# A change to a kernel

A Trainium2 kernel in Tile for eight cores. Each change is traced through the code before it is run; then its result is given, and at the end why.

## The inputs

From the reference program:

~~~python
D_MODEL = 1024
BATCH = 1
SEQ = 512
DEPTH = 1
N_HEADS = 8
HEAD_DIM = 64
ATTN_WIDTH = N_HEADS * HEAD_DIM
MOBA_BLOCK = 256
MOBA_TOPK = 3
Q_BLOCK = 128
POOL_WINDOWS = (2, 4, 8, 16)
N_POOL_GROUPS = 4
POOL_WIDTH = D_MODEL // 2
POOL_GROUP = POOL_WIDTH // N_POOL_GROUPS
N_BUCKETS = 32
MAX_DISTANCE = 128
D_FF = 2816
CONV_WIDTH = 3
N_BRANCHES = 2
ALPHA = (2.0 * DEPTH) ** 0.25
BETA = (8.0 * DEPTH) ** -0.25
LN_EPS = 1e-5
IN_COLS = 3 * ATTN_WIDTH + POOL_WIDTH + N_BRANCHES * D_MODEL
NEG = -1e30
kernel_name = "hybrid_moba_pool_gated_deepnorm"
_drawn_inputs = setup_float32
def setup_float32(seed: int = 0) -> dict:
    key = jax.random.key(0)
    ks = jax.random.split(key, 20)
    f32 = jnp.float32
    nrm = lambda k, shape, s: jax.random.normal(k, shape, f32) * s
    x = jax.random.normal(ks[0], (BATCH, SEQ, D_MODEL), f32)
    w_in = nrm(ks[1], (DEPTH, D_MODEL, IN_COLS), D_MODEL ** -0.5)
    col_scale = jnp.ones((IN_COLS,), f32).at[2 * ATTN_WIDTH:3 * ATTN_WIDTH].set(BETA)
    w_in = w_in * col_scale
    rel_bias = nrm(ks[2], (N_HEADS, N_BUCKETS), 0.5)
    w_pool_group = nrm(ks[3], (DEPTH, N_POOL_GROUPS, POOL_GROUP, POOL_GROUP), POOL_GROUP ** -0.5)
    pool_scale = 1.0 + nrm(ks[4], (DEPTH, POOL_WIDTH), 0.02)
    w_branch_attn = nrm(ks[5], (DEPTH, ATTN_WIDTH, D_MODEL), ATTN_WIDTH ** -0.5 * BETA)
    w_branch_pool = nrm(ks[6], (DEPTH, POOL_WIDTH, D_MODEL), POOL_WIDTH ** -0.5 * BETA)
    w_out = nrm(ks[7], (DEPTH, D_MODEL, D_MODEL), D_MODEL ** -0.5 * BETA)
    ln1_g = 1.0 + nrm(ks[8], (DEPTH, D_MODEL), 0.02)
    ln1_b = nrm(ks[9], (DEPTH, D_MODEL), 0.02)
    w_ffn_in = nrm(ks[10], (DEPTH, D_MODEL, 2 * D_FF), D_MODEL ** -0.5)
    conv_w = nrm(ks[11], (DEPTH, CONV_WIDTH, D_FF), CONV_WIDTH ** -0.5)
    conv_b = nrm(ks[12], (DEPTH, D_FF), 0.01)
    w_ffn_out = nrm(ks[13], (DEPTH, D_FF, D_MODEL), D_FF ** -0.5 * BETA)
    ln2_g = 1.0 + nrm(ks[14], (DEPTH, D_MODEL), 0.02)
    ln2_b = nrm(ks[15], (DEPTH, D_MODEL), 0.02)
    return {"x": x, "w_in": w_in, "rel_bias": rel_bias, "w_pool_group": w_pool_group,
            "pool_scale": pool_scale, "w_branch_attn": w_branch_attn, "w_branch_pool": w_branch_pool,
            "w_out": w_out, "ln1_g": ln1_g, "ln1_b": ln1_b, "w_ffn_in": w_ffn_in,
            "conv_w": conv_w, "conv_b": conv_b, "w_ffn_out": w_ffn_out,
            "ln2_g": ln2_g, "ln2_b": ln2_b}
def setup_float32(seed=0):
    import zlib
    import numpy as np
    out = dict(_drawn_inputs(seed))
    spreads = {}
    factors = {'rel_bias': 8.0,
     'pool_scale': 25.232,
     'w_branch_attn': 3.195,
     'ln1_g': 2.857,
     'ln1_b': 2.706,
     'conv_b': 22.808,
     'ln2_g': 8.253,
     'ln2_b': 8.231}
    for name, (base, spread) in spreads.items():
        noise = np.random.default_rng([zlib.crc32(name.encode()), seed]).standard_normal(out[name].shape)
        drawn = base * np.exp(spread * noise) if base else spread * noise
        out[name] = __import__('jax').numpy.asarray(drawn.astype(out[name].dtype))
    for name, factor in factors.items():
        out[name] = (out[name] * factor).astype(out[name].dtype)
    return out
def setup_inputs():
    return {k: jnp.asarray(v).astype(jnp.bfloat16) for k, v in setup_float32(0).items()}
~~~

## The kernel

This version passes the check below.

~~~python
import math
import ml_dtypes
import numpy as np
import concourse.bass as bass
from concourse import mybir
BF = mybir.dt.bfloat16
F32 = mybir.dt.float32
ACT = mybir.ActivationFunctionType
ALU = mybir.AluOpType
AX = mybir.AxisListType
bf16 = ml_dtypes.bfloat16
S, D, H, HD = 512, 1024, 8, 64
FF = 2816
FC = FF // 8
NB = FC // 16
ALPHA = 2.0 ** 0.25
EPS = 1e-5
NF = 639
A_HI = float(np.asarray(ALPHA, dtype=bf16))
A_LO = float(np.asarray(ALPHA - A_HI, dtype=bf16))
def input_shard_spec():
    chip = ("core_a", "core_b", "hbm")
    return {"rel_bias": (chip, None), "w_branch_attn": (None, None, chip)}
def _bucket_table():
    n = np.arange(0, 512)
    nf = np.maximum(n, 1).astype(np.float32)
    large = 16 + (np.log(nf / np.float32(16)) / np.float32(math.log(8.0)) * np.float32(16)).astype(np.int32)
    large = np.minimum(large, 31)
    return np.where(n < 16, n, large)
def _consts():
    eye = np.eye(128, dtype=np.float32)
    ident = np.concatenate([eye, eye[::-1]], axis=1).astype(bf16)
    bk = _bucket_table()
    oh = np.zeros((33, NF), np.float32)
    for i in range(NF):
        d = 511 - i
        if d < 0:
            oh[32, i] = 1
        else:
            oh[bk[d], i] = 1
    band = np.zeros((8, 128, 304), np.float32)
    k = np.arange(128)[:, None]
    j = np.arange(144)[None, :]
    for c in range(8):
        w = (2, 4, 8, 16)[c // 2]
        m = ((j - k >= 0) & (j - k < w)).astype(np.float32)
        dg = (j == k).astype(np.float32)
        first = m / np.minimum(j + 1, w) - dg
        fhi = first.astype(bf16).astype(np.float32)
        band[c, :, 0:144] = m / w - dg
        band[c, :, 144:288] = fhi
        band[c, :, 288:304] = (first - fhi)[:, :16]
    return ident, oh.astype(bf16), band.astype(bf16)
def kernel(tc, ins, outs):
    nc = tc.nc
    out = outs[0]
    ident_np, oneh_np, band_np = _consts()
    c_ident = nc.inline_tensor(ident_np, name="c_ident")
    c_oneh = nc.inline_tensor(oneh_np, name="c_oneh")
    c_band = nc.inline_tensor(band_np, name="c_band")
    x, w_in = ins["x"], ins["w_in"]
    fscr = nc.dram_tensor("fscr", [NF + 1], BF)
    PSUM = bass.MemoryType.PSUM
    with (
        nc.allow_non_contiguous_dma(reason="small loads"),
        tc.tile_pool(name="w", bufs=1) as wp,
        tc.tile_pool(name="ps", bufs=8, space=PSUM) as pp,
    ):
        ctr = [0]
        def T(shape, dt=BF, name=None):
            ctr[0] += 1
            nm = name or f"t{ctr[0]}"
            return wp.tile(list(shape), dt, name=nm, tag=nm)
        def PS(shape=(128, 512), dt=F32):
            ctr[0] += 1
            return pp.tile(list(shape), dt, name=f"ps{ctr[0]}", tag="ps")
        def after(load, ev):
            tc.add_manual_dep(load.ins, ev.ins.name,
                              mybir.DependencyInfo(mybir.DependencyClass.Sync, mybir.DependencyReason.DATA),
                              reason="keep the DMA queues free for the exchange")
        def after(load, ev):
            tc.add_manual_dep(load.ins, ev.ins.name,
                              mybir.DependencyInfo(mybir.DependencyClass.Sync, mybir.DependencyReason.DATA),
                              reason="keep the DMA queues free for the exchange")
        nt = (8, 8, 6)
        mm = nc.tensor.matmul
        pid = nc.sync.partition_id()
        xs = [T([128, D], name=f"x{i}") for i in range(4)]
        ident = T([128, 256], name="ident")
        alph = T([128, 256], name="alph")
        oneh = T([33, NF], name="oneh")
        rb = T([33, 1], name="rb")
        frow = T([1, NF + 1], name="frow")
        hank = T([128, 512], name="hank")
        wq = T([128, 8, 4, 64], name="wq")
        wg = T([128, 2, 8, 128], name="wg")
        band = T([128, 304], name="band")
        xo = T([128, 512], name="xo")
        wpg = T([128, 4, 128], name="wpg")
        psc4 = T([4, 128], name="psc4")
        wbp = T([128, 4, 128], name="wbp")
        wba = T([128, 4, 128], name="wba")
        wo = T([128, 8, D], name="wo")
        lnp = T([2, 4, 512], name="lnp")
        cw4 = T([4, FC], name="cw4")
        wfi = T([128, 2, 8, FC], name="wfi")
        wfo = T([128, NB, D], name="wfo")
        r_a = [T([128, 4, 256], name=f"r_a{i}") for i in range(2)]
        r_p = T([128, 4, S], name="r_p")
        r_m = T([128, 8, 64], name="r_m")
        r_h = [T([128, 8, 4, 64], name=f"r_h{i}") for i in range(2)]
        r_g = [T([128, 8, 64], name="r_g0"), T([128, 8, 64], name="r_g1"), T([128, 6, 64], name="r_g2")]
        r_fin = T([128, 8, 512], name="r_fin")
        shared = [*r_a, r_p, r_m, *r_h, *r_g, r_fin]
        eye = ident[:, 0:128]
        anti = ident[:, 128:256]
        with (
            tc.collective(replica_groups=[list(range(8))], shared_outs=[t[:] for t in shared], sems=10) as cc,
            tc.manual_schedule(),
        ):
            s_a0, s_a1, s_p, s_m, s_h0, s_h1, s_g0, s_g1, s_g2, s_fin = cc.sems
            wt = T([128, 512], name="wt")
            nc.vector.memset(wt[:], 0.0)
            nc.vector.memset(rb[:], -1e30)
            nc.vector.memset(frow[:, NF:], 0.0)
            nhalf = T([128, 1], F32, name="nhalf")
            nc.gpsimd.memset(nhalf[:], -0.5)
            nc.scalar.dma_start(out=ident[:], in_=c_ident[:, :])
            nc.scalar.dma_start(out=rb[0:32, :], in_=ins["rel_bias"][0, :].unsqueeze(1))
            nc.scalar.dma_start(out=oneh[:], in_=c_oneh[:, :])
            nc.scalar.preload_act_table(ACT.Exp)
            def ldx(i):
                nc.sync.dma_start(out=xs[i][:], in_=x[0, i * 128:(i + 1) * 128, :])
            def ldq(t):
                nc.sync.dma_start(
                    out=wq[:, :, t, :],
                    in_=w_in[0, :, bass.ds(pid * 64 + t * 512, 64)].rearrange("(c p) n -> p c n", p=128))
            def ldg(t):
                nc.sync.dma_start(
                    out=wg[:, t, :, :],
                    in_=w_in[0, :, bass.ds(pid * 128 + 2048 + t * 1024, 128)].rearrange("(c p) n -> p c n", p=128))
            def ldo(c):
                return nc.sync.dma_start(out=wo[:, 2 * c:2 * c + 2, :],
                                         in_=ins["w_out"][0, c * 256:(c + 1) * 256, :].rearrange("(c p) n -> p c n", p=128))
            def ldi(c2, s):
                return nc.sync.dma_start(
                    out=wfi[:, s, c2 * 4:(c2 + 1) * 4, :],
                    in_=ins["w_ffn_in"][0, c2 * 512:(c2 + 1) * 512, bass.ds(pid * FC + s * FF, FC)].rearrange("(c p) n -> p c n", p=128))
            def ldln(i):
                nme = ("ln1_g", "ln1_b", "ln2_g", "ln2_b")[i]
                nc.sync.dma_start(out=lnp[:, i, :], in_=ins[nme][0, :].rearrange("(h n) -> h n", h=2))
            wfo_r = ins["w_ffn_out"][0].rearrange("(R f) n -> R f n", R=8)
            wfo_pieces = [(t, R) for t in range(3) for R in range(8)]
            def ldwfo(*events):
                t, R = wfo_pieces.pop(0)
                ld = nc.sync.dma_start(
                    out=wfo[R * 16:(R + 1) * 16, 8 * t:8 * t + nt[t], :],
                    in_=wfo_r[R, 128 * t:128 * t + 16 * nt[t], :].rearrange("(a b) n -> a b n", a=16))
                for ev in events:
                    after(ld, ev)
            warm_ps = PS()
            def warm(n):
                for _ in range(n):
                    mm(warm_ps[:], wt[:, 0:128], wt[:], start=True, stop=True)
            ldx(0)
            ldx(1)
            ldq(0)
            ldq(1)
            ldx(2)
            warm(5)
            for i in range(0, NF, 512):
                n = min(512, NF - i)
                ps = PS()
                mm(ps[0:1, 0:n], rb[:], oneh[:, i:i + n], start=True, stop=True)
                (nc.scalar.copy if i == 0 else nc.vector.tensor_copy)(frow[:, i:i + n], ps[0:1, 0:n])
            f1 = frow[:, 0:512]
            hv = [list(q) for q in f1.ap]
            nc.sync.dma_start(out=hank[:], in_=bass.AP(tensor=f1.tensor, offset=f1.offset, ap=[hv[0], [1, 128], [1, 512]]))
            ldx(3)
            ldq(2)
            ldq(3)
            ldg(0)
            nc.sync.dma_start(out=psc4[:], in_=ins["pool_scale"][0, :].rearrange("(g d) -> g d", g=4))
            ldg(1)
            nc.sync.dma_start(out=band[:], in_=c_band[bass.ds(pid, 1), :, :].rearrange("o p f -> (o p) f"))
            nc.sync.dma_start(out=wpg[:], in_=ins["w_pool_group"][0].rearrange("g c d -> (g c) d").rearrange("(p b) d -> p b d", b=4))
            nc.sync.dma_start(out=wbp[:], in_=ins["w_branch_pool"][0, :, bass.ds(pid * 128, 128)].rearrange("(g p) n -> p g n", p=128))
            nc.sync.dma_start(out=wba[:], in_=ins["w_branch_attn"][0].rearrange("(p b) n -> p b n", b=4))
            ldo(0)
            for h in range(2):
                nc.sync.dma_start(out=xo[h * 64:(h + 1) * 64, :],
                                  in_=x[0, bass.ds(pid * 64, 64), h * 512:(h + 1) * 512])
            xT = T([128, 8, S], name="xT")
            qT = T([64, S], name="qT")
            kT = T([64, S], name="kT")
            qk_ps = PS()
            def xtr(i):
                ps = PS([128, 8, 128], BF)
                for c in range(8):
                    nc.tensor.transpose(ps[:, c, :], xs[i][:, c * 128:(c + 1) * 128], eye)
                nc.vector.tensor_copy(xT[:, 0:4, i * 128:(i + 1) * 128], ps[:, 0:4, :])
                nc.scalar.copy(xT[:, 4:8, i * 128:(i + 1) * 128], ps[:, 4:8, :])
            def qk(i):
                sl = slice(i * 128, (i + 1) * 128)
                for c in range(8):
                    mm(qk_ps[:, sl], wq[:, c, 0:2, :], xT[:, c, sl], start=(c == 0), stop=(c == 7))
                nc.scalar.mul(qT[:, sl], qk_ps[0:64, sl], 0.125)
                nc.vector.tensor_copy(kT[:, sl], qk_ps[64:128, sl])
            xtr(0)
            warm(1)
            xtr(1)
            warm(2)
            qk(0)
            qk(1)
            xtr(2)
            xtr(3)
            qk(2)
            warm(1)
            qk(3)
            sps = {}
            nm = T([128, 4], F32, name="nm")
            P = {i: T([128, 128 * (i + 1)], name=f"P{i}") for i in range(4)}
            den = T([128, 4], F32, name="den")
            rinv = T([128, 4], F32, name="rinv")
            diag = T([128, 4, 128], name="diag")
            PT = {i: T([128, i + 1, 128], name=f"PT{i}") for i in range(4)}
            for i in (3, 2, 1, 0):
                n = 128 * (i + 1)
                ps = sps[i] = PS()
                mm(ps[:, 0:n], qT[:, i * 128:(i + 1) * 128], kT[:, 0:n], start=True, stop=False)
                mm(ps[:, 0:n], anti, hank[:, 384 - 128 * i:512], start=False, stop=True)
                nc.vector.tensor_reduce(nm[:, i:i + 1], ps[:, 0:n], axis=AX.X, op=ALU.max, negate=True)
                nc.scalar.activation(P[i][:], ps[:, 0:n], ACT.Exp, bias=nm[:, i:i + 1], accum_out=den[:, i:i + 1])
            v1 = T([128, 4, 64], name="v1")
            pn = T([128, 4, 64], name="pn")
            vp_ps = PS([128, 4, 128])
            for i in range(4):
                for c in range(8):
                    mm(vp_ps[:, i, :], xT[:, c, i * 128:(i + 1) * 128], wq[:, c, 2:4, :], start=(c == 0), stop=(c == 7))
            def sdiag(i):
                nc.vector.reciprocal(rinv[:, i:i + 1], den[:, i:i + 1])
                nc.vector.tensor_scalar(diag[:, i, :], eye, rinv[:, i:i + 1], 0.5, op0=ALU.mult, op1=ALU.mult)
            pt_ps = {}
            def ptr(i):
                ps = pt_ps[i] = PS([128, 4, 128])
                for k in range(i + 1):
                    mm(ps[:, k, :], P[i][:, k * 128:(k + 1) * 128], diag[:, i, :], start=True, stop=True)
            tg = [T([128, S], name=f"tg{i}") for i in range(2)]
            g_ps = [None, None]
            def gate(br, c0, c1):
                if c0 == 0:
                    g_ps[br] = PS()
                for c in range(c0, c1):
                    mm(g_ps[br][:], wg[:, br, c, :], xT[:, c, :], start=(c == 0), stop=(c == 7))
                if c1 == 8:
                    nc.scalar.activation(tg[br][:], g_ps[br][:], ACT.Tanh, scale=0.5)
            dT = T([64, S], name="dT")
            aT = [T([64, 256], name=f"aT{i}") for i in range(2)]
            sdiag(3)
            ptr(3)
            nc.scalar.copy(pn[:], vp_ps[:, :, 64:128])
            sdiag(2)
            nc.vector.tensor_copy(v1[:], vp_ps[:, :, 0:64])
            ptr(2)
            nc.vector.tensor_copy(PT[3][:, 0:2, :], pt_ps[3][:, 0:2, :])
            nc.scalar.copy(PT[3][:, 2:4, :], pt_ps[3][:, 2:4, :])
            sdiag(1)
            sdiag(0)
            gate(0, 0, 2)
            d_ps = PS()
            mm(d_ps[0:64, 0:144], pn[:, 0, :], band[:, 144:288], start=True, stop=False, skip_group_check=True)
            mm(d_ps[0:64, 0:16], pn[:, 0, :], band[:, 288:304], start=False, stop=False, skip_group_check=True)
            for i in range(1, 4):
                n = min(144, S - 128 * i)
                mm(d_ps[0:64, 128 * i:128 * i + n], pn[:, i, :], band[:, 0:n], start=False, stop=(i == 3), skip_group_check=True)
            nc.vector.tensor_copy(PT[2][:], pt_ps[2][:, 0:3, :])
            o_ps = PS()
            def pv(i):
                for k in range(i + 1):
                    mm(o_ps[0:64, i * 128:(i + 1) * 128], v1[:, k, :], PT[i][:, k, :], start=(k == 0), stop=(k == i))
            ptr(1)
            ptr(0)
            nc.scalar.copy(dT[:], d_ps[0:64, :])
            cc.remote_dma_broadcast_einops(r_p[:], dT[:], remote_sem=s_p, repeat="R (a b) s -> S (R a) b s", sizes=dict(b=4))
            pv(3)
            nc.scalar.copy(PT[1][:], pt_ps[1][:, 0:2, :])
            nc.vector.tensor_copy(PT[0][:], pt_ps[0][:, 0:1, :])
            pv(2)
            nc.vector.tensor_copy(aT[1][:], o_ps[0:64, 256:512])
            cc.remote_dma_broadcast_einops(r_a[1][:], aT[1][:], remote_sem=s_a1, repeat="R (a b) s -> S (R a) b s", sizes=dict(b=4))
            gate(0, 2, 4)
            pv(1)
            pv(0)
            ev = nc.vector.tensor_copy(aT[0][:], o_ps[0:64, 0:256])
            cc.remote_dma_broadcast_einops(r_a[0][:], aT[0][:], remote_sem=s_a0, repeat="R (a b) s -> S (R a) b s", sizes=dict(b=4))
            after(ldo(1), ev)
            nc.sync.dma_start(out=cw4[0:3, :], in_=ins["conv_w"][0, :, bass.ds(pid * FC, FC)])
            nc.sync.dma_start(out=cw4[3:4, :], in_=ins["conv_b"][:, bass.ds(pid * FC, FC)])
            ldo(2)
            ldln(0)
            ldln(1)
            ldo(3)
            gate(0, 4, 8)
            sc_ps = PS([128, 4, 4], BF)
            nc.tensor.transpose(sc_ps[:, 0, :], psc4[:], ident[0:4, 0:4])
            psc = T([128, 4], name="psc")
            nc.vector.tensor_copy(psc[:], sc_ps[:, 0, :])
            sw = T([128, 4, 128], name="sw")
            nc.vector.tensor_tensor(sw[:], wbp[:], psc[:].unsqueeze(2).to_broadcast([128, 4, 128]), op=ALU.mult)
            wt_ps = PS([128, 4, 128], BF)
            for b in range(4):
                nc.tensor.transpose(wt_ps[:, b, :], wpg[:, b, :], eye)
            wpT = T([128, 4, 128], name="wpT")
            nc.vector.tensor_copy(wpT[:], wt_ps[:])
            gate(1, 0, 4)
            wc_ps = PS([128, 4, 128])
            for b in range(4):
                for g in range(4):
                    mm(wc_ps[32 * g:32 * g + 32, b, :], wpT[:, b, 32 * g:32 * g + 32], sw[:, g, :],
                       start=True, stop=True, tile_position=(0, 32 * g), skip_group_check=True)
            wc = T([128, 4, 128], name="wc")
            nc.vector.tensor_scalar(wc[:], wc_ps[:], 0.5, None, op0=ALU.mult)
            gate(1, 4, 8)
            for i in range(2):
                nc.gpsimd.tensor_scalar(alph[:, i * 128:(i + 1) * 128], eye, (A_HI, A_LO)[i], None, op0=ALU.mult)
            pairf = T([128, 256], F32, name="pairf")
            for o, op in ((0, ALU.add), (128, ALU.subtract)):
                for h in range(2):
                    nc.gpsimd.tensor_tensor(pairf[:, o + h * 64:o + h * 64 + 64], eye[:, h * 64:h * 64 + 64],
                                            eye[:, 64 - h * 64:128 - h * 64], op=op)
            nc.gpsimd.tensor_scalar(pairf[:], pairf[:], 0.5, None, op0=ALU.mult)
            sel = T([2, 2, 64], name="sel")
            nc.gpsimd.tensor_copy(sel[:], ident[0:2, 0:2].unsqueeze(2).to_broadcast([2, 2, 64]))
            cc.wait_inc(s_p, 16, acquire=[r_p[:]])
            yp = PS()
            for b in range(4):
                mm(yp[:], wc[:, b, :], r_p[:, b, :], start=(b == 0), stop=(b == 3))
            m1 = T([128, S], name="m1")
            nc.vector.scalar_tensor_tensor(m1[:], tg[1][:], 1.0, yp[:], op0=ALU.add, op1=ALU.mult)
            m0 = T([128, S], name="m0")
            mx = T([128, S], name="mx")
            for i in (1, 0):
                sl = slice(i * 256, (i + 1) * 256)
                cc.wait_inc((s_a0, s_a1)[i], 16, acquire=[r_a[i][:]])
                ya = PS()
                for b in range(4):
                    mm(ya[:, 0:256], wba[:, b, :], r_a[i][:, b, :], start=(b == 0), stop=(b == 3))
                nc.vector.scalar_tensor_tensor(m0[:, sl], tg[0][:, sl], 1.0, ya[:, 0:256], op0=ALU.add, op1=ALU.mult)
                ev = nc.vector.tensor_tensor(mx[:, sl], m0[:, sl], m1[:, sl], op=ALU.add)
            cc.remote_dma_broadcast_einops(r_m[:], mx[:], remote_sem=s_m, rearrange="R p (S s) -> S p R s", sizes=dict(S=8))
            after(ldi(0, 0), ev)
            ldi(0, 1)
            ldln(2)
            ldi(1, 0)
            ldln(3)
            ldi(1, 1)
            cw_ps = PS([128, 3, 4], BF)
            cw = T([128, 3, 4], F32, name="cw")
            for t in range(3):
                nc.tensor.transpose(cw_ps[0:16 * nt[t], t, :], cw4[:, 128 * t:128 * t + 16 * nt[t]], ident[0:4, 0:4])
                nc.scalar.copy(cw[0:16 * nt[t], t, :], cw_ps[0:16 * nt[t], t, :])
            lnt = {}
            def lnrep(i):
                nme = ("ln1_g", "ln1_b", "ln2_g", "ln2_b")[i]
                ps = PS()
                mm(ps[:], sel[:], lnp[:, i, :], start=True, stop=True)
                lnt[nme] = T([128, 512], name=nme)
                nc.scalar.copy(lnt[nme][:], ps[:])
            warm(2)
            z1 = PS()
            for i in range(2):
                mm(z1[:], alph[:, i * 128:(i + 1) * 128], xo[:], start=(i == 0), stop=False, skip_group_check=True)
            cc.wait_inc(s_m, 16, acquire=[r_m[:]])
            for c in range(8):
                for h in range(2):
                    mm(z1[h * 64:(h + 1) * 64, :], r_m[:, c, :], wo[:, c, h * 512:(h + 1) * 512],
                       start=False, stop=(c == 7), skip_group_check=True)
            lnrep(0)
            lnrep(1)
            def ln_stats(z, nme, fill):
                st = T([128, 6], F32, name=nme + "st")
                nc.vector.bn_stats(st[:], z[:])
                mv = T([128, 2], F32, name=nme + "mv")
                nc.vector.bn_aggr(mv[:], st[:])
                sp = PS([128, 4])
                mm(sp[:, 0:2], pairf[:, 0:128], mv[:], start=True, stop=True)
                mm(sp[:, 2:3], pairf[:, 128:256], mv[:, 0:1], start=True, stop=True)
                warm(fill)
                s3 = T([128, 3], F32, name=nme + "s3")
                nc.vector.tensor_copy(s3[:], sp[:, 0:3])
                ve = T([128, 2], F32, name=nme + "ve")
                nc.vector.tensor_scalar(ve[:, 0:1], s3[:, 2:3], s3[:, 2:3], EPS, op0=ALU.mult, op1=ALU.add)
                nc.vector.tensor_tensor(ve[:, 0:1], ve[:, 0:1], s3[:, 1:2], op=ALU.add)
                nc.gpsimd.tensor_tensor(ve[:, 1:2], ve[:, 0:1], nhalf[:], op=ALU.pow)
                return s3[:, 0:1], ve[:, 1:2]
            mu, rs = ln_stats(z1, "l1", 8)
            nc.scalar.preload_act_table(ACT.Gelu)
            t1 = T([128, 512], name="l1t")
            h1 = T([128, 512], name="l1o")
            for half in range(2):
                sl = slice(half * 256, (half + 1) * 256)
                nc.vector.tensor_scalar(t1[:, sl], z1[:, sl], mu, rs, op0=ALU.subtract, op1=ALU.mult)
                nc.vector.tensor_tensor(t1[:, sl], t1[:, sl], lnt["ln1_g"][:, sl], op=ALU.mult)
                nc.vector.tensor_tensor(h1[:, sl], t1[:, sl], lnt["ln1_b"][:, sl], op=ALU.add)
                hps = PS([128, 2, 128], BF)
                for j in range(2):
                    jj = half * 2 + j
                    nc.tensor.transpose(hps[:, j, :], h1[:, jj * 128:(jj + 1) * 128], eye)
                hT = T([128, 4, 64], name=f"hT{half}")
                ev = nc.scalar.copy(hT[:].rearrange("p (j h) r -> p j (h r)", h=2), hps[:])
                cc.remote_dma_broadcast_einops(r_h[half][:], hT[:], remote_sem=(s_h0, s_h1)[half], repeat="R p c s -> S p R c s")
                warm(3)
            ldwfo()
            ldwfo()
            ldwfo(ev)
            ldwfo()
            lnrep(2)
            lnrep(3)
            warm(6)
            cc.wait_inc(s_h0, 16, acquire=[r_h[0][:]])
            cc.wait_inc(s_h1, 16, acquire=[r_h[1][:]])
            fps = {}
            for s in range(2):
                for t in range(3):
                    fps[s, t] = PS()
            mms = []
            def ffn_in(half, s, t):
                n = nt[t] * 16
                for jj in range(4):
                    j, h = half * 2 + jj // 2, jj % 2
                    mms.append(mm(fps[s, t][0:n, :], wfi[:, s, h * 4 + j, 128 * t:128 * t + n], r_h[half][:, :, jj, :],
                                  start=(half == 0 and jj == 0), stop=(half == 1 and jj == 3)))
            cv, ge, gT = {}, {}, {}
            def conv_a(t):
                n = nt[t] * 16
                a = fps[0, t]
                cv[t] = T([128, S], F32, name=f"cv{t}")
                nc.scalar.activation(cv[t][0:n, :], a[0:n, :], ACT.Identity, bias=cw[0:n, t, 3:4], scale=cw[0:n, t, 2:3])
                nc.vector.scalar_tensor_tensor(cv[t][0:n, 1:], a[0:n, 0:S - 1], cw[0:n, t, 1:2], cv[t][0:n, 1:], op0=ALU.mult, op1=ALU.add)
                nc.vector.scalar_tensor_tensor(cv[t][0:n, 2:], a[0:n, 0:S - 2], cw[0:n, t, 0:1], cv[t][0:n, 2:], op0=ALU.mult, op1=ALU.add)
            def conv_g(t):
                n = nt[t] * 16
                ge[t] = T([128, S], BF, name=f"ge{t}")
                nc.scalar.activation(ge[t][0:n, :], cv[t][0:n, :], ACT.Gelu)
            def glu(t):
                n = nt[t] * 16
                gT[t] = T([n, S], BF, name=f"gT{t}")
                nc.vector.tensor_tensor(gT[t][:], fps[1, t][0:n, :], ge[t][0:n, :], op=ALU.mult)
                cc.remote_dma_broadcast_einops(r_g[t][:], gT[t][:], remote_sem=(s_g0, s_g1, s_g2)[t],
                                               rearrange="R (a b) (S s) -> S (R a) b s", sizes=dict(a=16, S=8))
            for t in range(3):
                ffn_in(0, 0, t)
            for t in range(3):
                ffn_in(1, 0, t)
            conv_a(0)
            conv_a(1)
            conv_g(0)
            conv_a(2)
            conv_g(1)
            conv_g(2)
            for t in range(3):
                ffn_in(0, 1, t)
                ffn_in(1, 1, t)
                glu(t)
            for i in range(len(wfo_pieces)):
                k = 5 * i // 2 - 3
                ldwfo(*([mms[k]] if k >= 0 else []))
            z2 = PS()
            for i in range(2):
                mm(z2[:], alph[:, i * 128:(i + 1) * 128], h1[:], start=(i == 0), stop=False, skip_group_check=True)
            for t in range(3):
                cc.wait_inc((s_g0, s_g1, s_g2)[t], 16, acquire=[r_g[t][:]])
                for b in range(nt[t]):
                    cb = t * 8 + b
                    for h in range(2):
                        mm(z2[h * 64:(h + 1) * 64, :], r_g[t][:, b, :], wfo[:, cb, h * 512:(h + 1) * 512],
                           start=False, stop=(cb == NB - 1), skip_group_check=True)
            mu, rs = ln_stats(z2, "l2", 0)
            t2 = T([128, 512], name="l2t")
            o2 = T([128, 512], name="l2o")
            nc.vector.tensor_scalar(t2[:], z2[:], mu, rs, op0=ALU.subtract, op1=ALU.mult)
            nc.vector.tensor_tensor(t2[:], t2[:], lnt["ln2_g"][:], op=ALU.mult)
            nc.vector.tensor_tensor(o2[:], t2[:], lnt["ln2_b"][:], op=ALU.add)
            cc.remote_dma_broadcast_einops(r_fin[:], o2[:], remote_sem=s_fin, repeat="R p f -> S p R f")
            cc.wait_inc(s_fin, 16, acquire=[r_fin[:]])
        for h in range(2):
            nc.sync.dma_start(out=out[0, :, h * 512:(h + 1) * 512].rearrange("(R r) n -> r R n", R=8),
                              in_=r_fin[h * 64:(h + 1) * 64, :, :])
~~~

## The check

Each version is built for the chip and then run in the instruction-level simulator with its race detector on. The run must end, and the outputs must be finite and agree with the reference within bounds. A version can fail by a data race, a semaphore race, a deadlock, NaN or inf, wrong values, a read of memory that it has not written, or a refusal by the build. The simulator fills memory that was never written with NaN and refuses most reads of bytes that still belong to an earlier tile. Tile gives a tile its slot at its first write; tiles of one tag take their slots in the order in which the code first writes them, while other ready work may be reordered; a deadlock over slots is found when the kernel is built. The race detector takes semaphore waits and drains, with what follows from them, as order. Queue order serves between TensorE's matmuls and transposes, except in the row-tile case below; on another engine it does not order a compute instruction's write after an earlier compute instruction's read, whatever the distance. It also counts as data races, when nothing orders them, two engines on one PSUM bank and 32-partition quadrant, reads included; two matmuls from different row tiles of one tiling mode into one bank and quadrant; and two Pool instructions in which different Q7 cores both read or both write the same 16 partitions, the cores being counted from each operand's start partition. A wait on an engine's compute instruction covers its earlier compute instructions. Most reads of SBUF or PSUM bytes last written under another tensor's name are refused, padding included.

## Change 1, to the kernel above

~~~diff
--- before.py
+++ after.py
@@ -108,17 +108,18 @@
         r_a = [T([128, 4, 256], name=f"r_a{i}") for i in range(2)]
         r_p = T([128, 4, S], name="r_p")
         r_m = T([128, 8, 64], name="r_m")
-        r_h = [T([128, 8, 4, 64], name=f"r_h{i}") for i in range(2)]
+        r_h = [T([128, 8, 2, 64], name=f"r_h{i}") for i in range(4)]
         r_g = [T([128, 8, 64], name="r_g0"), T([128, 8, 64], name="r_g1"), T([128, 6, 64], name="r_g2")]
-        r_fin = T([128, 8, 512], name="r_fin")
-        shared = [*r_a, r_p, r_m, *r_h, *r_g, r_fin]
+        r_fin = [T([128, 8, 256], name=f"r_fin{i}") for i in range(2)]
+        shared = [*r_a, r_p, r_m, *r_h, *r_g, *r_fin]
         eye = ident[:, 0:128]
         anti = ident[:, 128:256]
         with (
-            tc.collective(replica_groups=[list(range(8))], shared_outs=[t[:] for t in shared], sems=10) as cc,
+            tc.collective(replica_groups=[list(range(8))], shared_outs=[t[:] for t in shared], sems=13) as cc,
             tc.manual_schedule(),
         ):
-            s_a0, s_a1, s_p, s_m, s_h0, s_h1, s_g0, s_g1, s_g2, s_fin = cc.sems
+            s_a0, s_a1, s_p, s_m, s_g0, s_g1, s_g2, *s_fin = cc.sems[0:9]
+            s_h = cc.sems[9:13]
             wt = T([128, 512], name="wt")
             nc.vector.memset(wt[:], 0.0)
             nc.vector.memset(rb[:], -1e30)
@@ -129,6 +130,12 @@
             nc.scalar.dma_start(out=rb[0:32, :], in_=ins["rel_bias"][0, :].unsqueeze(1))
             nc.scalar.dma_start(out=oneh[:], in_=c_oneh[:, :])
             nc.scalar.preload_act_table(ACT.Exp)
+            chain = []
+            def paced(ld, depth=3):
+                chain.append(ld)
+                if len(chain) > depth:
+                    after(ld, chain[-1 - depth])
+                return ld
             def ldx(i):
                 nc.sync.dma_start(out=xs[i][:], in_=x[0, i * 128:(i + 1) * 128, :])
             def ldq(t):
@@ -140,56 +147,23 @@
                     out=wg[:, t, :, :],
                     in_=w_in[0, :, bass.ds(pid * 128 + 2048 + t * 1024, 128)].rearrange("(c p) n -> p c n", p=128))
             def ldo(c):
-                return nc.sync.dma_start(out=wo[:, 2 * c:2 * c + 2, :],
-                                         in_=ins["w_out"][0, c * 256:(c + 1) * 256, :].rearrange("(c p) n -> p c n", p=128))
+                paced(nc.sync.dma_start(out=wo[:, c, :], in_=ins["w_out"][0, c * 128:(c + 1) * 128, :]))
             def ldi(c2, s):
-                return nc.sync.dma_start(
+                paced(nc.sync.dma_start(
                     out=wfi[:, s, c2 * 4:(c2 + 1) * 4, :],
-                    in_=ins["w_ffn_in"][0, c2 * 512:(c2 + 1) * 512, bass.ds(pid * FC + s * FF, FC)].rearrange("(c p) n -> p c n", p=128))
+                    in_=ins["w_ffn_in"][0, c2 * 512:(c2 + 1) * 512, bass.ds(pid * FC + s * FF, FC)].rearrange("(c p) n -> p c n", p=128)))
             def ldln(i):
                 nme = ("ln1_g", "ln1_b", "ln2_g", "ln2_b")[i]
                 nc.sync.dma_start(out=lnp[:, i, :], in_=ins[nme][0, :].rearrange("(h n) -> h n", h=2))
             wfo_r = ins["w_ffn_out"][0].rearrange("(R f) n -> R f n", R=8)
-            wfo_pieces = [(t, R) for t in range(3) for R in range(8)]
-            def ldwfo(*events):
-                t, R = wfo_pieces.pop(0)
-                ld = nc.sync.dma_start(
+            def ldwfo(t, R):
+                paced(nc.sync.dma_start(
                     out=wfo[R * 16:(R + 1) * 16, 8 * t:8 * t + nt[t], :],
-                    in_=wfo_r[R, 128 * t:128 * t + 16 * nt[t], :].rearrange("(a b) n -> a b n", a=16))
-                for ev in events:
-                    after(ld, ev)
+                    in_=wfo_r[R, 128 * t:128 * t + 16 * nt[t], :].rearrange("(a b) n -> a b n", a=16)))
             warm_ps = PS()
             def warm(n):
                 for _ in range(n):
                     mm(warm_ps[:], wt[:, 0:128], wt[:], start=True, stop=True)
-            ldx(0)
-            ldx(1)
-            ldq(0)
-            ldq(1)
-            ldx(2)
-            warm(5)
-            for i in range(0, NF, 512):
-                n = min(512, NF - i)
-                ps = PS()
-                mm(ps[0:1, 0:n], rb[:], oneh[:, i:i + n], start=True, stop=True)
-                (nc.scalar.copy if i == 0 else nc.vector.tensor_copy)(frow[:, i:i + n], ps[0:1, 0:n])
-            f1 = frow[:, 0:512]
-            hv = [list(q) for q in f1.ap]
-            nc.sync.dma_start(out=hank[:], in_=bass.AP(tensor=f1.tensor, offset=f1.offset, ap=[hv[0], [1, 128], [1, 512]]))
-            ldx(3)
-            ldq(2)
-            ldq(3)
-            ldg(0)
-            nc.sync.dma_start(out=psc4[:], in_=ins["pool_scale"][0, :].rearrange("(g d) -> g d", g=4))
-            ldg(1)
-            nc.sync.dma_start(out=band[:], in_=c_band[bass.ds(pid, 1), :, :].rearrange("o p f -> (o p) f"))
-            nc.sync.dma_start(out=wpg[:], in_=ins["w_pool_group"][0].rearrange("g c d -> (g c) d").rearrange("(p b) d -> p b d", b=4))
-            nc.sync.dma_start(out=wbp[:], in_=ins["w_branch_pool"][0, :, bass.ds(pid * 128, 128)].rearrange("(g p) n -> p g n", p=128))
-            nc.sync.dma_start(out=wba[:], in_=ins["w_branch_attn"][0].rearrange("(p b) n -> p b n", b=4))
-            ldo(0)
-            for h in range(2):
-                nc.sync.dma_start(out=xo[h * 64:(h + 1) * 64, :],
-                                  in_=x[0, bass.ds(pid * 64, 64), h * 512:(h + 1) * 512])
             xT = T([128, 8, S], name="xT")
             qT = T([64, S], name="qT")
             kT = T([64, S], name="kT")
@@ -206,10 +180,39 @@
                     mm(qk_ps[:, sl], wq[:, c, 0:2, :], xT[:, c, sl], start=(c == 0), stop=(c == 7))
                 nc.scalar.mul(qT[:, sl], qk_ps[0:64, sl], 0.125)
                 nc.vector.tensor_copy(kT[:, sl], qk_ps[64:128, sl])
+            ldx(0)
+            ldx(1)
+            ldq(0)
+            ldq(1)
+            ldx(2)
+            warm(6)
             xtr(0)
+            for i in range(0, NF, 512):
+                n = min(512, NF - i)
+                ps = PS()
+                mm(ps[0:1, 0:n], rb[:], oneh[:, i:i + n], start=True, stop=True)
+                nc.scalar.copy(frow[:, i:i + n], ps[0:1, 0:n])
+            f1 = frow[:, 0:512]
+            hv = [list(q) for q in f1.ap]
+            nc.scalar.dma_start(out=hank[:], in_=bass.AP(tensor=f1.tensor, offset=f1.offset, ap=[hv[0], [1, 128], [1, 512]]))
+            ldx(3)
+            ldq(2)
+            ldq(3)
+            ldg(0)
+            nc.sync.dma_start(out=psc4[:], in_=ins["pool_scale"][0, :].rearrange("(g d) -> g d", g=4))
+            ldg(1)
+            nc.sync.dma_start(out=band[:], in_=c_band[bass.ds(pid, 1), :, :].rearrange("o p f -> (o p) f"))
+            nc.sync.dma_start(out=wpg[:], in_=ins["w_pool_group"][0].rearrange("g c d -> (g c) d").rearrange("(p b) d -> p b d", b=4))
+            nc.sync.dma_start(out=wbp[:], in_=ins["w_branch_pool"][0, :, bass.ds(pid * 128, 128)].rearrange("(g p) n -> p g n", p=128))
+            nc.sync.dma_start(out=wba[:], in_=ins["w_branch_attn"][0].rearrange("(p b) n -> p b n", b=4))
+            ldo(0)
+            ldo(1)
+            for h in range(2):
+                nc.sync.dma_start(out=xo[h * 64:(h + 1) * 64, :],
+                                  in_=x[0, bass.ds(pid * 64, 64), h * 512:(h + 1) * 512])
             warm(1)
             xtr(1)
-            warm(2)
+            warm(3)
             qk(0)
             qk(1)
             xtr(2)
@@ -291,15 +294,25 @@
             gate(0, 2, 4)
             pv(1)
             pv(0)
-            ev = nc.vector.tensor_copy(aT[0][:], o_ps[0:64, 0:256])
+            nc.vector.tensor_copy(aT[0][:], o_ps[0:64, 0:256])
             cc.remote_dma_broadcast_einops(r_a[0][:], aT[0][:], remote_sem=s_a0, repeat="R (a b) s -> S (R a) b s", sizes=dict(b=4))
-            after(ldo(1), ev)
+            ldo(2)
             nc.sync.dma_start(out=cw4[0:3, :], in_=ins["conv_w"][0, :, bass.ds(pid * FC, FC)])
+            ldo(3)
             nc.sync.dma_start(out=cw4[3:4, :], in_=ins["conv_b"][:, bass.ds(pid * FC, FC)])
-            ldo(2)
+            ldo(4)
             ldln(0)
+            ldo(5)
             ldln(1)
-            ldo(3)
+            ldo(6)
+            ldo(7)
+            for c2 in range(2):
+                for s in range(2):
+                    ldi(c2, s)
+                    ldln(2 + c2) if s else None
+            for t in range(3):
+                for R in range(8):
+                    ldwfo(t, R)
             gate(0, 4, 8)
             sc_ps = PS([128, 4, 4], BF)
             nc.tensor.transpose(sc_ps[:, 0, :], psc4[:], ident[0:4, 0:4])
@@ -323,11 +336,10 @@
             gate(1, 4, 8)
             for i in range(2):
                 nc.gpsimd.tensor_scalar(alph[:, i * 128:(i + 1) * 128], eye, (A_HI, A_LO)[i], None, op0=ALU.mult)
-            pairf = T([128, 256], F32, name="pairf")
-            for o, op in ((0, ALU.add), (128, ALU.subtract)):
-                for h in range(2):
-                    nc.gpsimd.tensor_tensor(pairf[:, o + h * 64:o + h * 64 + 64], eye[:, h * 64:h * 64 + 64],
-                                            eye[:, 64 - h * 64:128 - h * 64], op=op)
+            pairf = T([128, 128], F32, name="pairf")
+            for h in range(2):
+                nc.gpsimd.tensor_tensor(pairf[:, h * 64:h * 64 + 64], eye[:, h * 64:h * 64 + 64],
+                                        eye[:, 64 - h * 64:128 - h * 64], op=ALU.add)
             nc.gpsimd.tensor_scalar(pairf[:], pairf[:], 0.5, None, op0=ALU.mult)
             sel = T([2, 2, 64], name="sel")
             nc.gpsimd.tensor_copy(sel[:], ident[0:2, 0:2].unsqueeze(2).to_broadcast([2, 2, 64]))
@@ -346,14 +358,8 @@
                 for b in range(4):
                     mm(ya[:, 0:256], wba[:, b, :], r_a[i][:, b, :], start=(b == 0), stop=(b == 3))
                 nc.vector.scalar_tensor_tensor(m0[:, sl], tg[0][:, sl], 1.0, ya[:, 0:256], op0=ALU.add, op1=ALU.mult)
-                ev = nc.vector.tensor_tensor(mx[:, sl], m0[:, sl], m1[:, sl], op=ALU.add)
+                nc.vector.tensor_tensor(mx[:, sl], m0[:, sl], m1[:, sl], op=ALU.add)
             cc.remote_dma_broadcast_einops(r_m[:], mx[:], remote_sem=s_m, rearrange="R p (S s) -> S p R s", sizes=dict(S=8))
-            after(ldi(0, 0), ev)
-            ldi(0, 1)
-            ldln(2)
-            ldi(1, 0)
-            ldln(3)
-            ldi(1, 1)
             cw_ps = PS([128, 3, 4], BF)
             cw = T([128, 3, 4], F32, name="cw")
             for t in range(3):
@@ -382,54 +388,52 @@
                 nc.vector.bn_stats(st[:], z[:])
                 mv = T([128, 2], F32, name=nme + "mv")
                 nc.vector.bn_aggr(mv[:], st[:])
+                nc.vector.scalar_tensor_tensor(mv[:, 1:2], mv[:, 0:1], mv[:, 0:1], mv[:, 1:2], op0=ALU.mult, op1=ALU.add)
                 sp = PS([128, 4])
-                mm(sp[:, 0:2], pairf[:, 0:128], mv[:], start=True, stop=True)
-                mm(sp[:, 2:3], pairf[:, 128:256], mv[:, 0:1], start=True, stop=True)
+                mm(sp[:, 0:2], pairf[:], mv[:], start=True, stop=True)
                 warm(fill)
-                s3 = T([128, 3], F32, name=nme + "s3")
-                nc.vector.tensor_copy(s3[:], sp[:, 0:3])
+                s3 = T([128, 1], F32, name=nme + "s3")
                 ve = T([128, 2], F32, name=nme + "ve")
-                nc.vector.tensor_scalar(ve[:, 0:1], s3[:, 2:3], s3[:, 2:3], EPS, op0=ALU.mult, op1=ALU.add)
-                nc.vector.tensor_tensor(ve[:, 0:1], ve[:, 0:1], s3[:, 1:2], op=ALU.add)
+                nc.scalar.copy(s3[:], sp[:, 0:1])
+                nc.vector.tensor_tensor(ve[:, 0:1], sp[:, 0:1], sp[:, 0:1], op=ALU.mult)
+                nc.vector.scalar_tensor_tensor(ve[:, 0:1], sp[:, 1:2], EPS, ve[:, 0:1], op0=ALU.add, op1=ALU.subtract)
                 nc.gpsimd.tensor_tensor(ve[:, 1:2], ve[:, 0:1], nhalf[:], op=ALU.pow)
                 return s3[:, 0:1], ve[:, 1:2]
+            def norm(z, t1, o, mu, rs, nme, pieces, n):
+                sls = [slice(i * n, (i + 1) * n) for i in pieces]
+                for sl in sls:
+                    nc.vector.tensor_scalar(t1[:, sl], z[:, sl], mu, rs, op0=ALU.subtract, op1=ALU.mult)
+                for sl in sls:
+                    nc.vector.tensor_tensor(t1[:, sl], t1[:, sl], lnt[nme + "_g"][:, sl], op=ALU.mult)
+                for sl in sls:
+                    nc.vector.tensor_tensor(o[:, sl], t1[:, sl], lnt[nme + "_b"][:, sl], op=ALU.add)
             mu, rs = ln_stats(z1, "l1", 8)
             nc.scalar.preload_act_table(ACT.Gelu)
             t1 = T([128, 512], name="l1t")
             h1 = T([128, 512], name="l1o")
-            for half in range(2):
-                sl = slice(half * 256, (half + 1) * 256)
-                nc.vector.tensor_scalar(t1[:, sl], z1[:, sl], mu, rs, op0=ALU.subtract, op1=ALU.mult)
-                nc.vector.tensor_tensor(t1[:, sl], t1[:, sl], lnt["ln1_g"][:, sl], op=ALU.mult)
-                nc.vector.tensor_tensor(h1[:, sl], t1[:, sl], lnt["ln1_b"][:, sl], op=ALU.add)
-                hps = PS([128, 2, 128], BF)
-                for j in range(2):
-                    jj = half * 2 + j
-                    nc.tensor.transpose(hps[:, j, :], h1[:, jj * 128:(jj + 1) * 128], eye)
-                hT = T([128, 4, 64], name=f"hT{half}")
-                ev = nc.scalar.copy(hT[:].rearrange("p (j h) r -> p j (h r)", h=2), hps[:])
-                cc.remote_dma_broadcast_einops(r_h[half][:], hT[:], remote_sem=(s_h0, s_h1)[half], repeat="R p c s -> S p R c s")
-                warm(3)
-            ldwfo()
-            ldwfo()
-            ldwfo(ev)
-            ldwfo()
+            for i in range(4):
+                if i % 2 == 0:
+                    norm(z1, t1, h1, mu, rs, "ln1", (i, i + 1), 128)
+                hps = PS([128, 128], BF)
+                nc.tensor.transpose(hps[:], h1[:, i * 128:(i + 1) * 128], eye)
+                hT = T([128, 2, 64], name=f"hT{i}")
+                nc.scalar.copy(hT[:].rearrange("p h r -> p (h r)"), hps[:])
+                cc.remote_dma_broadcast_einops(r_h[i][:], hT[:], remote_sem=s_h[i], repeat="R p c s -> S p R c s")
+                if i % 2:
+                    warm(2)
             lnrep(2)
             lnrep(3)
-            warm(6)
-            cc.wait_inc(s_h0, 16, acquire=[r_h[0][:]])
-            cc.wait_inc(s_h1, 16, acquire=[r_h[1][:]])
+            for i in range(4):
+                cc.wait_inc(s_h[i], 16, acquire=[r_h[i][:]])
             fps = {}
             for s in range(2):
                 for t in range(3):
                     fps[s, t] = PS()
-            mms = []
-            def ffn_in(half, s, t):
+            def ffn_in(j, s, t):
                 n = nt[t] * 16
-                for jj in range(4):
-                    j, h = half * 2 + jj // 2, jj % 2
-                    mms.append(mm(fps[s, t][0:n, :], wfi[:, s, h * 4 + j, 128 * t:128 * t + n], r_h[half][:, :, jj, :],
-                                  start=(half == 0 and jj == 0), stop=(half == 1 and jj == 3)))
+                for h in range(2):
+                    mm(fps[s, t][0:n, :], wfi[:, s, h * 4 + j, 128 * t:128 * t + n], r_h[j][:, :, h, :],
+                       start=(j == 0 and h == 0), stop=(j == 3 and h == 1))
             cv, ge, gT = {}, {}, {}
             def conv_a(t):
                 n = nt[t] * 16
@@ -448,10 +452,12 @@
                 nc.vector.tensor_tensor(gT[t][:], fps[1, t][0:n, :], ge[t][0:n, :], op=ALU.mult)
                 cc.remote_dma_broadcast_einops(r_g[t][:], gT[t][:], remote_sem=(s_g0, s_g1, s_g2)[t],
                                                rearrange="R (a b) (S s) -> S (R a) b s", sizes=dict(a=16, S=8))
+            for j in range(2):
+                for t in range(3):
+                    ffn_in(j, 0, t)
             for t in range(3):
-                ffn_in(0, 0, t)
-            for t in range(3):
-                ffn_in(1, 0, t)
+                ffn_in(2, 0, t)
+                ffn_in(3, 0, t)
             conv_a(0)
             conv_a(1)
             conv_g(0)
@@ -459,12 +465,9 @@
             conv_g(1)
             conv_g(2)
             for t in range(3):
-                ffn_in(0, 1, t)
-                ffn_in(1, 1, t)
+                for j in range(4):
+                    ffn_in(j, 1, t)
                 glu(t)
-            for i in range(len(wfo_pieces)):
-                k = 5 * i // 2 - 3
-                ldwfo(*([mms[k]] if k >= 0 else []))
             z2 = PS()
             for i in range(2):
                 mm(z2[:], alph[:, i * 128:(i + 1) * 128], h1[:], start=(i == 0), stop=False, skip_group_check=True)
@@ -478,11 +481,12 @@
             mu, rs = ln_stats(z2, "l2", 0)
             t2 = T([128, 512], name="l2t")
             o2 = T([128, 512], name="l2o")
-            nc.vector.tensor_scalar(t2[:], z2[:], mu, rs, op0=ALU.subtract, op1=ALU.mult)
-            nc.vector.tensor_tensor(t2[:], t2[:], lnt["ln2_g"][:], op=ALU.mult)
-            nc.vector.tensor_tensor(o2[:], t2[:], lnt["ln2_b"][:], op=ALU.add)
-            cc.remote_dma_broadcast_einops(r_fin[:], o2[:], remote_sem=s_fin, repeat="R p f -> S p R f")
-            cc.wait_inc(s_fin, 16, acquire=[r_fin[:]])
-        for h in range(2):
-            nc.sync.dma_start(out=out[0, :, h * 512:(h + 1) * 512].rearrange("(R r) n -> r R n", R=8),
-                              in_=r_fin[h * 64:(h + 1) * 64, :, :])
+            norm(z2, t2, o2, mu, rs, "ln2", (0, 1), 256)
+            for i in range(2):
+                cc.remote_dma_broadcast_einops(r_fin[i][:], o2[:, i * 256:(i + 1) * 256], remote_sem=s_fin[i], repeat="R p f -> S p R f")
+            for i in range(2):
+                cc.wait_inc(s_fin[i], 16, acquire=[r_fin[i][:]])
+        for i in range(2):
+            for h in range(2):
+                nc.sync.dma_start(out=out[0, :, h * 512 + i * 256:h * 512 + (i + 1) * 256].rearrange("(R r) n -> r R n", R=8),
+                                  in_=r_fin[i][h * 64:(h + 1) * 64, :, :])
~~~

### Trace

1. Hunks in order.
   - `r_h` becomes four `[128, 8, 2, 64]` tiles, `r_fin` becomes two `[128, 8, 256]` tiles, and `sems` goes from 10 to 13.
   - `paced` chains loads three deep. `ldo`, `ldi` and `ldwfo` use it, and the old event waits go.
   - The bias row moves after `xtr(0)`, both `frow` copies go to ScalarE, and the `hank` load goes to the scalar queue.
   - All `wo`, `wfi` and `wfo` loads are issued early.
   - `pairf` shrinks to `[128, 128]`.
   - `ln_stats` is rewritten, and `norm` is new.
   - Four transposes and four broadcasts replace two halves.
   - `ffn_in` takes one `j`.
   - The output goes out in two pieces.

2. Semaphores. `cc.sems[0:9]` holds nine entries. Seven are named, so `*s_fin` takes two, and `cc.sems[9:13]` gives four to `s_h`. Each of the 13 serves one broadcast and one wait for 16: a0, a1, p, m, g0 to g2, fin0, fin1, h0 to h3. No semaphore is shared by two broadcasts, so no wait can be met by another's increment.

3. Space. Four `r_h` tiles take 4 × 2,048 = 8,192 bytes per partition, the same as 2 × 4,096 before. Two `r_fin` tiles take 2 × 4,096, the same as 8,192. `pairf` falls from 1,024 to 512 bytes. Nothing grows.

4. Can `paced` make a cycle? Trip 1 is `ldo(0)`, with `chain` of length 1 and no edge. Trip 4 is `ldo(3)`, where `chain[-4]` is `ldo(0)`. The last `ldwfo(2, 7)` depends on the load three before it. Every edge points back to an earlier DMA of the same queue, and none of these loads waits on an exchange. The edges run one way only, so the queue drains.

5. Is every weight byte still written? `ldo` runs for c = 0, 1, then 2 to 7. Piece c writes `wo[:, c, :]` from rows `c * 128`, which is what `(c p) n -> p c n` gave. `ldi` covers all four (c2, s) pairs. `ldln` runs for 0, 1, then `2 + c2` at s = 1, which gives 2 and 3. `ldwfo` covers 3 × 8 = 24 pieces. All bytes precede their readers by Tile's tracked data dependence.

6. The bias row. `nc.scalar.copy(frow[:, i:i + n], ...)` writes 0..511 and then 512..638, and the memset writes 639. `hank` reads up to 127 + 511 = 638, so it meets only written bytes. Could the DMA on the scalar queue overtake the copies? Both are accesses that Tile tracks, and it places the completion wait. `rb` and `oneh` are loaded before the matmuls.

7. PSUM slots, eight of them. The new first-write order is `warm_ps`, `xtr(0)`, two bias tiles, `xtr(1)`, `qk_ps`, `xtr(2)`, `xtr(3)`, then `sps` 3 to 0. Only `warm_ps` and `qk_ps` persist there, and the others are freed by copies, or for `sps` by the `tensor_reduce` and the Exp, that need no later slot. In the tail come `z1`, two `lnrep` tiles, `sp`, four `hps`, two `lnrep`, six `fps`, `z2` and `sp`. `warm_ps` has its last use at `warm(2)` with i = 3, and `z1` ends in the `norm` of i = 2. The six `fps` with `z2` make seven. No slot cycle appears.

8. The exchange of h1. At i = 0, `norm` runs slices 0:128 and 128:256, so `h1` 0:256 exists before transposes 0 and 1. At i = 2 it runs 256:384 and 384:512, before transposes 2 and 3. `hps` is `[128, 128]` bf16, rows p and columns (h r), and `hT` keeps that as `[128, 2, 64]`. `ffn_in(j, s, t)` multiplies weight chunk `h * 4 + j` by `r_h[j][:, :, h, :]`, feature h·512 + j·128 + p, which agrees. The group starts at (j, h) = (0, 0) and stops at (3, 1). For s = 0 the order is j = 0 and 1 over all t, then 2 and 3 per t. For s = 1 it is 0 to 3. Each `fps` has its own bank, so another group's start clears nothing of it.

9. The statistics as algebra. `mv[:, 1:2]` becomes mean·mean + var, the second moment of the half-row. `pairf` is half of (identity + swapped identity), so `sp[:, 0:1]` is the row mean and `sp[:, 1:2]` the row second moment. The formula `(sp1 + EPS) - mean²` is the variance plus EPS. The formula is right.

10. The operands of that formula. `nc.scalar.copy(s3[:], sp[:, 0:1])` and the next VectorE line read one bank from two engines. Does that race? Tile serialises any two-engine pair on a bank within one tensor, so it does not. The next line is different:
   `nc.vector.tensor_tensor(ve[:, 0:1], sp[:, 0:1], sp[:, 0:1], op=ALU.mult)`.
   `sp = PS([128, 4])` is a PSUM tile, so both tensor inputs come from PSUM. The Trainium skill's page PSUM — Partial Sum Buffer allows a VectorE instruction at most one tensor input from PSUM, and says the chip reads a second one as zeros without reporting an error. Pointer scalars are exempt, but these are the in0 and in1 of `tensor_tensor`, not scalars. The old code copied `sp` to SBUF `s3` before squaring. The following `scalar_tensor_tensor` takes `sp[:, 1:2]` and SBUF `ve`, one PSUM input, and is legal.

11. What would follow if no check stopped it? The mean² term would be zero, and `ve` would be the second moment plus EPS. For a row of 1,024 nearly centred values, mean² is about 1/1024 of the variance. The scale would then move by about 0.05 percent, below bf16 rounding. Wrong values beyond the bounds are therefore unlikely. The illegal operand shows as a refusal or not at all. Whether the builder enforces the rule is not in the printed lines.

12. The output. `o2[:, i * 256:(i + 1) * 256]` fills `r_fin[i]` as `[128, 8, 256]`. The stores take rows `h * 64` onwards to columns `h * 512 + i * 256`. The four pieces cover 1,024 columns once, each after its own wait.

13. Weighing. Schedule, slots, semaphores and indices hold. The one fault is step 10, present on every schedule and met when the first `ln_stats` is traced: two PSUM tensor inputs to one VectorE instruction, an operand pair that the hardware rules do not allow. The forecast is a refusal by the build. The remaining doubt is that the rule goes unenforced, in which case step 11 points to a pass.

Verdict before the run: the build refuses it (chance of passing: 30 in 100).

### Result

The version was refused by the build.

~~~text
AssertionError: tensor_tensor: in0 and in1 cannot both be in PSUM; an instruction reads at most one non-scalar input from PSUM (copy one to SBUF first)
~~~

## Trying a fix

Step 10 found this fault: the message's in0 and in1 are both `sp[:, 0:1]`, in the line that squares the row mean. A repair can supply an SBUF operand; the ScalarE copy already puts that mean in `s3`. No other printed VectorE line pairs two PSUM tensors.

~~~diff
--- before.py
+++ after.py
@@ -396,5 +396,5 @@
                 ve = T([128, 2], F32, name=nme + "ve")
                 nc.scalar.copy(s3[:], sp[:, 0:1])
-                nc.vector.tensor_tensor(ve[:, 0:1], sp[:, 0:1], sp[:, 0:1], op=ALU.mult)
+                nc.vector.tensor_tensor(ve[:, 0:1], s3[:], s3[:], op=ALU.mult)
                 nc.vector.scalar_tensor_tensor(ve[:, 0:1], sp[:, 1:2], EPS, ve[:, 0:1], op0=ALU.add, op1=ALU.subtract)
                 nc.gpsimd.tensor_tensor(ve[:, 1:2], ve[:, 0:1], nhalf[:], op=ALU.pow)
~~~

Both inputs of the square now lie in SBUF, in fp32, with the mean unchanged. Tile tracks the new dependence on the ScalarE copy, and no tile or PSUM slot is added. The build stopped inside `ln_stats`, so the four `r_h` broadcasts and the sliced `o2` broadcasts after it are still untested. Their shapes, counts and slots hold on reading, so a pass is likely. Chance of passing: 86 in 100.

The patched version passed the check.

The run confirms that the operand pair was the fault. The patched version was not run on a chip. The patch cures it: both factors of the square are now SBUF data. It gives up only the square's direct read of `sp`. Tile already serialised that read with the ScalarE copy on one bank. Changing just one input to `s3[:]` would also do. The pass covers the broadcasts together; no run tested one hunk alone.

## Why change 1 failed

The deciding rule is the one-PSUM-input limit for VectorE, which the Trainium skill's PSUM page gives and the builder enforces for `tensor_tensor`. Naming the same address twice does not help, because the rule counts inputs. Before the change, `nc.vector.tensor_copy(s3[:], sp[:, 0:3])` moved the statistics to SBUF, and no later line of `ln_stats` read the PSUM tile.

On a chip. The build refuses this version, so no program exists and nothing reaches a chip.

The trace in hindsight. Step 10 decided the case: it separated tensor inputs from pointer scalars and found the next `scalar_tensor_tensor` legal.

The doubt left in steps 11 and 13, whether the builder enforces the rule, is settled by the message: it does. Step 11 rested on a guess of nearly centred rows. Its arithmetic holds (half of 1/1024 is about 0.05 percent), but that case was not run. The conclusions of steps 2 to 8 and 12 on semaphores, space, pacing, slots and indices agree with the pass of the patched version, which alters one line of the statistics.

To carry over. When a change to VectorE arithmetic drops a copy from PSUM to SBUF, check each following two-tensor instruction for in0 and in1 both in PSUM, the same slice used twice included; a pointer scalar does not count.
